# A change to a kernel

A Trainium2 kernel in raw Bass. Each change is traced through the code before it is run; then its result is given, and at the end why.

## The inputs

From the reference program:

~~~python
D_MODEL = 1024
BATCH = 1
SEQ = 1024
DEPTH = 1
DEC_BATCH = 8
DEC_SEQ = 8
PAST_LEN = 8192
PAGE_SIZE = 128
RW_HEAD = 64
RW_HEADS = D_MODEL // 128
RW_DIM = RW_HEADS * RW_HEAD
RW_DECAY_LORA = 64
RW_A_LORA = 64
RW_GATE_LORA = 128
RW_LN_EPS = 64e-5
RW_COLS = 3 * RW_DIM + RW_DECAY_LORA + RW_A_LORA + RW_GATE_LORA
SSM_DIM = D_MODEL
SSM_HEAD = 64
SSM_HEADS = SSM_DIM // SSM_HEAD
SSM_GROUPS = 2
SSM_STATE = 128
SSM_CONV = 4
SSM_CHUNK = 128
SSM_CONV_DIM = SSM_DIM + 2 * SSM_GROUPS * SSM_STATE
SSM_COLS = SSM_DIM + SSM_CONV_DIM + SSM_HEADS
GATE_COLS = 2 * D_MODEL
IN_COLS = RW_COLS + SSM_COLS + GATE_COLS
PEER_HEADS = 8
PEER_NKEYS = 128
PEER_EXPERTS = PEER_NKEYS * PEER_NKEYS
PEER_TOPK = 16
PEER_DKEY = 256
PEER_BLOCK = 128
NORM_EPS = 1e-6
kernel_name = 'rwkv7_mamba2_peer_hybrid_step'
~~~

The reference program's inputs, by name, type and shape:

~~~text
x_prompt: float32 [1, 1024, 1024]
x_sample: float32 [8, 8, 1024]
c_prompt: float32 [1, 1024]
c_sample: float32 [8, 1024]
state_shift: float32 [1, 8, 1024]
state_wkv: float32 [1, 8, 8, 64, 64]
state_conv: float32 [1, 8, 3, 1536]
state_ssm: float32 [1, 8, 16, 64, 128]
w_ada: float32 [1, 1024, 6144]
b_ada: float32 [1, 6144]
norm1_g: float32 [1, 1024]
w_in: float32 [1, 1024, 6416]
rw_mu: float32 [1, 1792]
rw_w0: float32 [1, 512]
rw_w2: float32 [1, 64, 512]
rw_a0: float32 [1, 512]
rw_a2: float32 [1, 64, 512]
rw_g2: float32 [1, 128, 512]
rw_k_k: float32 [1, 512]
rw_k_a: float32 [1, 512]
rw_r_k: float32 [1, 8, 64]
rw_ln_w: float32 [1, 512]
rw_ln_b: float32 [1, 512]
ssm_conv_w: float32 [1, 4, 1536]
ssm_conv_b: float32 [1, 1536]
ssm_dt_bias: float32 [1, 16]
ssm_A_log: float32 [1, 16]
ssm_D: float32 [1, 16]
ssm_norm_w: float32 [1, 1024]
w_pa: float32 [1, 512, 1024]
w_pb: float32 [1, 1024, 1024]
w_out: float32 [1, 1024, 1024]
norm2_g: float32 [1, 1024]
peer_wq: float32 [1, 1024, 2048]
peer_keys: float32 [1, 8, 2, 128, 128]
peer_u: float32 [1, 16384, 1024]
peer_v: float32 [1, 16384, 1024]
final_g: float32 [1024]
w_ada_f: float32 [1024, 2048]
b_ada_f: float32 [2048]
~~~

## The kernel

This version passes the check below. Parts that the changes do not touch are left out, as marked.

~~~python
from contextlib import ExitStack
import numpy as np
import concourse.bass as bass
from concourse import mybir
F32 = mybir.dt.float32
F32R = mybir.dt.float32r
I32 = mybir.dt.int32
U32 = mybir.dt.uint32
ALU = mybir.AluOpType
ACT = mybir.ActivationFunctionType
AX = mybir.AxisListType
P = 128
D = 1024
KC = D // P
SEQ = 1024
NSEQ, DSEQ = 8, 8
T = SEQ + NSEQ * DSEQ
TX = 1 + SEQ + NSEQ * (DSEQ + 1)
TXE = TX + TX % 2
NCOND = 1 + NSEQ
RH, RD = 8, 64
RDIM = RH * RD
NPAIR = RDIM // P
SH, SD, SG, SN = 16, 64, 2, 128
# ... lines 25 to 27 left out
RW_TILES = 14
PROJ_TILES = 50
XBC_TILES = 12
XBC0, RW0, Z0, GATE0, DT0 = 0, 12, 26, 34, 50
CL = 64
# ... lines 33 to 36 left out
PH, NK, TOPK = 8, 128, 16
# ... lines 38 to 53 left out
COPY_STRAIGHT, COPY_LOOP, COPY_CHUNK = 1, 2, 3
# ... lines 55 to 59 left out
        self.sem, self.steps, self.n, self.lead = sem, list(steps), len(steps), lead
# ... lines 61 to 70 left out
    def now(self, step, r):
        return r * self.n + (self.n * self.lead + self.steps.index(step) + 1)
# ... lines 73 to 82 left out
def banked(ps):
    return flat(ps[:, :, :])[:, BANKED_AT:BANKED_AT + T]
class Core:
    def __init__(self, nc, ctx, io):
        self.nc, self.ctx, self.io, self.sems, self.old = nc, ctx, io, [], []
    def sem(self, name):
        self.sems.append(self.nc.alloc_semaphore(name=name))
        return self.sems[-1]
    def retire(self, *living):
        self.old += [s_ for s_ in self.sems if s_ not in living]
        self.sems = list(living)
# ... lines 94 to 96 left out
    def twin(self, name, shape, at=None):
        if at is None:
            at = self.nc.sbuf_base - 4 * int(np.prod(shape[1:]))
        return self.nc.alloc_sbuf_tensor_at(name, shape, dtype=F32R, offset=at)
    def lasting(self, name, shape, dt=F32):
        return self.ctx.enter_context(self.nc.sbuf_tensor(name, shape, dt))
ADA_FIRST = 16
ADA_STEP = (64 - ADA_FIRST) // NCH
def scale_gain(k, at, g):
# ... lines 106 to 114 stand in the diff
        ce = sb("ce", [P, KC, NCOND])
        w = [sb(f"ada_w{i}", [P, KC, 512]) for i in range(2)]
# ... lines 117 to 128 stand in the diff
        s_par = k.sem("params_loaded")
        s_w = [k.sem(f"ada_w{i}_loaded") for i in range(2)]
        s_x = [k.sem(f"x{i}_loaded") for i in range(4)]
# ... lines 132 to 135 left out
        s_mm = k.sem("ada_matmul_done")
        s_mod = k.sem("ada_mod_done")
        s_row = k.sem("ada_row_copied")
        s_turn = k.sem("ada_row_turned")
# ... lines 140 to 146 left out
        s_last = k.sem("shift_out_gathered")
        k.s_shift_out = k.sem("shift_out_stored")
        N1 = Progress(k.sem("norm1_scaled"), "prompt", "samples")
        MO = Progress(k.sem("norm1_modulated"), "prompt", "samples_scaled", "samples")
        s_h, s_l = k.sem("xe_high_made"), k.sem("xe_low_made")
        G = ADA_FIRST // 4
        with nc.Block() as block:
            @block.sync
            def _(sp):
                def weights(g):
                    if g >= 2:
                        sp.wait_ge(s_mm, g - 1)
                    sp.dma_start(w[g % 2][:, :, :], io["w_ada"][g]).then_inc(s_w[g % 2], 16)
# ... lines 160 to 171 stand in the diff
            def _(act):
                act.wait_ge(s_c, 16)
                nc.scalar.activation(ce[:, :, :], cT[:, :, :], ACT.Exp, scale=-1.0).then_inc(s_exp, 1)
                def row_copy(g):
                    act.wait_ge(s_mm, g + 1)
                    if g >= 2:
                        act.wait_ge(s_turn, g - 1)
                    nc.scalar.activation(row[g % 2][:, :], ps[g % 2][0:NCOND, :], ACT.Copy).then_inc(s_row, 1)
                act.wait_ge(s_xs, 16)
                for kc in range(KC):
                    act.wait_ge(s_x[kc // 2], 16)
# ... lines 183 to 185 left out
                    nc.scalar.activation(sq[:, kc % 2, SEQ:T], xs[:, kc, :], ACT.Square).then_inc(s_sq, 1)
# ... lines 187 to 189 left out
                nc.scalar.activation(rstd[:, :], psn[:, 0:T], ACT.Ln, scale=1.0 / D, bias=k.const[:, 0:1]).then_inc(s_r, 1)
# ... lines 191 to 193 left out
                    row_copy(g)
                act.wait_ge(s_pad, KC + 2)
# ... lines 196 to 201 stand in the diff
                nc.gpsimd.memset(k.ones[:, :], 1.0).then_inc(s_const, 1)
                nc.gpsimd.memset(k.pairones[:, :], 0.0).then_inc(s_const, 1)
# ... lines 204 to 214 left out
                nc.gpsimd.memset(xe[:, :, 0:1], 0.0).then_inc(s_pad, 1)
                nc.gpsimd.memset(xe[:, :, TX:TXE], 0.0).then_inc(s_pad, 1)
                make_masks(k, pool, s_mask)
# ... lines 218 to 226 stand in the diff
                    pe.wait_ge(s_w[g % 2], 16 * (g // 2 + 1))
                    if g >= 2:
                        pe.wait_ge(s_row, g - 1)
                    for kc in range(KC):
                        mm = nc.tensor.matmul(ps[g % 2][0:NCOND, :], cT[:, kc, :], w[g % 2][:, kc, :],
                                              start=kc == 0, stop=kc == KC - 1)
                    mm.then_inc(s_mm, 1)
                def turn(g):
                    pe.wait_ge(s_row, g + 1)
                    if g >= 2:
                        pe.wait_ge(s_mod, g - 1)
                    for m in range(4):
                        mm = nc.tensor.matmul(pst[g % 2][:, m * NCOND:(m + 1) * NCOND], row[g % 2][:, m * P:(m + 1) * P],
                                              k.ident[0:NCOND, 0:NCOND], start=True, stop=True)
                    mm.then_inc(s_turn, 1)
# ... lines 242 to 245 left out
                turn(0)
                pe.wait_ge(s_add, KC - 1)
                for a, b in TOK_CHUNKS_BANKED:
                    mm = nc.tensor.matmul(psn[:, a:b], k.ones[:, :], total[:, a:b], start=True, stop=True)
                mm.then_inc(s_sum, 1)
                for g in range(2, G):
# ... lines 252 to 257 stand in the diff
                dve.wait_ge(s_exp, 1)
                v.tensor_scalar(ce[:, :, :], ce[:, :, :], 1.0, None, ALU.add).then_inc(s_silu, 1)
# ... lines 260 to 263 left out
                for kc in range(1, KC):
# ... lines 265 to 267 left out
                    v.tensor_tensor(total[:, :], sq[:, 0, :] if kc == 1 else total[:, :], sq[:, kc % 2, :], ALU.add).then_inc(s_add, 1)
# ... lines 269 to 321 left out
LOOP_A = 6
A_TILES = XBC_TILES + RW_TILES
# ... lines 324 to 337 left out
class Projection:
    def __init__(self, k, ctx, xh, xl):
        nc = k.nc
        self.k, self.xh, self.xl = k, xh, xl
        sb = lambda n, s, dt=F32: ctx.enter_context(nc.sbuf_tensor(n, s, dt))
        self.w = [sb(f"in_w{i}", [P, KC, P]) for i in range(2)]
        self.wh, self.wl = ([sb(f"in_w_{n}{i}", [P, KC, P], F32R) for i in range(2)] for n in ("high", "low"))
        self.wdt = sb("in_wdt", [P, KC, SH])
        self.wdth, self.wdtl = (sb(f"in_wdt_{n}", [P, KC, SH], F32R) for n in ("high", "low"))
        self.out = [sb(f"in_out{i}", [P, TX]) for i in range(2)]
        self.ps = ctx.enter_context(nc.psum_tensor("in_ps", [P, 5, 512], F32))
        self.s_w = [k.sem(f"in_w{i}_loaded") for i in range(2)]
        self.s_wdt = k.sem("in_wdt_loaded")
        self.s_high = k.sem("in_w_high_made")
        self.s_low = k.sem("in_w_low_made")
        self.s_mm = k.sem("in_tile_multiplied")
        self.s_ev = k.sem("in_tile_evacuated")
# ... lines 355 to 382 stand in the diff
        self.products(self.wh[parity], self.wl[parity], P, parity, (0, 1))
        pe.wait_ge(self.s_ev, t + 2)
        self.products(self.wh[parity], self.wl[parity], P, parity, (2,)).then_inc(self.s_mm, 1)
    def out_of_psum(self, cols, parity):
        ac = self.k.nc.scalar
        n = EXT_CHUNKS[1][1]
        big = flat(self.ps[0:cols, 2 * parity:2 * parity + 2, :])[:, 0:n]
        ac.activation(self.out[parity][0:cols, 0:n], big, ACT.Copy)
        rest = self.ps[0:cols, 4, 256 * parity:256 * parity + TX - n]
        return ac.activation(self.out[parity][0:cols, n:TX], rest, ACT.Copy)
    def evac(self, act, t, parity, earlier):
        act.wait_ge(self.s_mm, t + 1)
        if not isinstance(earlier, int) or earlier:
            act.wait_ge(self.s_st[parity], 16 * earlier)
        self.out_of_psum(P, parity).then_inc(self.s_ev, 1)
# ... lines 398 to 403 stand in the diff
            pool.wait_ge(self.s_w[parity], 16 * earlier + 16)
            pool.wait_ge(self.s_high, one)
            pool.reg_alu(one, one, 1, ALU.max)
            self.split(pool, self.w[parity], self.wh[parity], self.wl[parity], t + 1)
        def store(t, parity):
            pool.wait_ge(self.s_ev, t + 3)
# ... lines 410 to 417 stand in the diff
            for parity in range(2):
                t = 2 * r + parity
                pool.wait_ge(self.s_mm, t + 1)
                split(t + 2, parity, r + 1)
                store(t, parity)
        for t in (PROJ_TILES - 2, PROJ_TILES - 1):
            store(t, t % 2)
        for t in (PROJ_TILES - 2, PROJ_TILES - 1):
# ... lines 426 to 435 stand in the diff
        SIZE = 3 * TX + 13 * T
        arena = ctx.enter_context(nc.sbuf_tensor("pre_arena", [P, SIZE], F32))
# ... lines 438 to 440 left out
        new = c_.take(P, NXBC, NCOND, PADP)
        hp, neg_a = c_.take(SH, 2), c_.take(SH, 1)
        dx = c_.take(SH, TX)
        dkeep, dtx, ex, sq, poly = (c_.take(SH, T) for n in range(5))
# ... lines 445 to 458 left out
        s_dt = k.sem("dt_loaded")
# ... lines 460 to 466 left out
        s_rows_copied = k.sem("in_v_rows_copied")
# ... lines 468 to 470 left out
        s_lx = k.sem("rwp_lora_loaded")
        s_x = k.sem("rwp_x_loaded")
        s_w = k.sem("rwp_weights_loaded")
        s_st = k.sem("rwp_stored")
        s_rkeep = k.sem("rwp_keep_step")
        s_lora = k.sem("rwp_lora_step")
        PE = Progress(k.sem("rwp_pe"), "gate", "zw", "za", "norm", "bonus")
        AC = Progress(k.sem("rwp_act"), "gate", "sw", "a", "lam", "linv", "lprev", "ln", "rn")
        DV = Progress(k.sem("rwp_dve"), "sub", "mix", "kkr", "sq", "cs", "csx", "norm_floor", "am", "kp", "kk",
# ... lines 480 to 485 stand in the diff
                def conv_load(m):
                    pj.stored(sp, XBC0 + m)
                    if m >= 2:
                        sp.wait_ge(CD.sem, CD.now("silu", m - 2))
                        sp.wait_ge(CA.sem, CA.now("new", m - 2))
# ... lines 491 to 499 stand in the diff
                sp.dma_start(state, io["convT"]).then_inc(s_state, 16)
# ... lines 501 to 521 stand in the diff
                sp.dma_start(k.first_chunk, io["rwc"][0]).then_inc(k.s_first_chunk, 16)
# ... lines 523 to 529 stand in the diff
                g.memset(keep[:, :], 1.0).then_inc(s_rkeep, 1)
                pool.wait_ge(s_keep, 1)
                g.memset(dkeep[:, 0:SEQ].rearrange("p (c t) -> p c t", t=SL)[:, :, 0:1], 0.0).then_inc(s_keep, 1)
                g.memset(dkeep[:, SEQ:T].rearrange("p (c t) -> p c t", t=DSEQ)[:, :, 0:1], 0.0).then_inc(s_keep, 1)
                pool.wait_ge(s_rkeep, 1)
                g.memset(keep[:, 0:SEQ].rearrange("p (c t) -> p c t", t=CL)[:, :, 0:1], 0.0).then_inc(s_rkeep, 1)
                g.memset(keep[:, SEQ:T].rearrange("p (c t) -> p c t", t=DSEQ)[:, :, 0:1], 0.0).then_inc(s_rkeep, 1)
                pj.pool_side(pool)
                k.clear_retired()
# ... lines 539 to 545 stand in the diff
                        pj.tile(pe, LOOP_A * r + j, j % 2)
                for t in range(LOOP_A * A_ROUNDS, A_TILES):
                    pj.tile(pe, t, t % 2)
# ... lines 549 to 552 left out
                for r in range(B_ROUNDS):
# ... lines 554 to 567 left out
                            pe.wait_ge(DV.sem, DV.now("sq", r))
# ... lines 569 to 572 left out
                    for j in range(LOOP_A):
                        pj.tile(pe, LOOP_A * r + (A_TILES + j), j % 2)
                        pair_product(r, j)
            @block.scalar
            def _(act):
# ... lines 578 to 594 left out
                with act.Fori(0, NXBC // 2) as r:
                    for h in range(2):
# ... lines 597 to 611 left out
                        act.dma_start(io["xbc"][m][:, SEQ:T].rearrange("p (s t) -> p s t", s=NSEQ),
                                      conv_sample_view(sg[h])[:, :, 0:DSEQ]).then_inc(s_out[h], 16)
                act.wait_ge(s_rows, 2)
                act.dma_start(io["ssd_rows"], rows).then_inc(s_fin, 16)
                act.wait_ge(CA.sem, CA.now("new", NXBC - 1))
                act.dma_start(io["conv_out"], new).then_inc(s_fin, 16)
# ... lines 618 to 639 stand in the diff
                    load(r)
                    def evac(j):
                        pj.evac(act, LOOP_A * r + (A_TILES + j), j % 2, (LOOP_A // 2) * r + (A_TILES + j) // 2)
                    evac(0)
                    act.wait_ge(PE.sem, PE.now("gate", r))
                    ac.activation(gate, pa[:, 0:T], ACT.Copy).then_inc(*AC.inc("gate"))
                    evac(1)
                    act.wait_ge(s_w, 32)
                    act.wait_ge(PE.sem, PE.now("zw", r))
                    act.wait_ge(DV.sem, DV.now("mix", r))
# ... lines 650 to 659 left out
                    act.wait_ge(DV.sem, DV.now("norm_floor", r))
                    ac.activation(rn, rn, ACT.Ln).then_inc(*AC.inc("ln"))
# ... lines 662 to 678 stand in the diff
                v = nc.vector
                n = [0]
# ... lines 681 to 684 left out
                dve.wait_ge(s_dt, 32)
# ... lines 686 to 743 left out
                    v.tensor_tensor(rn, kk, kk, ALU.mult).then_inc(*DV.inc("sq"))
# ... lines 745 to 771 left out
                    v.tensor_tensor(o[3], kp, linv, ALU.mult).then_inc(*DV.inc("outs"))
# ... lines 773 to 819 left out
def in_turn(parts):
    parts = list(parts)
    while parts:
        parts = [p_ for p_ in parts if next(p_, "end") != "end"]
# ... lines 824 to 827 left out
    def __init__(self, k, ctx, tag, h, other=None):
        sb = lambda n, s: ctx.enter_context(k.nc.sbuf_tensor(f"{tag}_{n}{h}", s, F32))
# ... lines 830 to 836 left out
    nc, PE, AC, DV, h = k.nc, b.PE, b.AC, b.DV, ch.h
    ps = b.ps
# ... lines 839 to 878 left out
    nc, PE, AC, h = k.nc, b.PE, b.AC, ch.h
# ... lines 880 to 889 left out
    v, PE, DV, h = k.nc.vector, b.PE, b.DV, ch.h
# ... lines 891 to 916 left out
class RwBuffers:
    def __init__(self, k, ctx, tag, levels, chunks, after_pe, after_act, after_dve, sets=1):
        sb = lambda n, s: ctx.enter_context(k.nc.sbuf_tensor(f"{tag}_{n}", s, F32))
# ... lines 920 to 923 left out
        self.ps = ctx.enter_context(k.nc.psum_tensor(f"{tag}_ps", [P, 8, 512], F32))
        each = lambda steps: [f"{s}_{h}" for h in chunks for s in steps]
        self.PE = Progress(k.sem(f"{tag}_pe"), *in_turn_steps(chunks, ["mt", "m", "tok"], [["mx"], ["xmx"]], levels), *each(after_pe))
        self.AC = Progress(k.sem(f"{tag}_act"), *in_turn_steps(chunks, ["tok"], [["mx"]], levels), *each(after_act))
        self.DV = Progress(k.sem(f"{tag}_dve"), *in_turn_steps(chunks, ["mt", "t0", "xy0"], [["t", "xy"]], levels), *each(after_dve))
class RwSampleInput:
    def __init__(self, k, ctx):
        right = lambda n, s: ctx.enter_context(k.nc.sbuf_tensor(f"rws_{n}", s, F32, side="right"))
        self.k, self.in5, self.S = k, right("in", [P, 5, NPAIR, CL]), right("state", [P, NSEQ, NPAIR, CL])
        self.s_in = k.sem("rws_loaded")
    def load(self, eng):
        io = self.k.io
        eng.dma_start(self.in5[:, :, :, :], io["rwc"][NCH]).then_inc(self.s_in, 16)
        eng.dma_start(self.S[:, :, :, :], io["wkvT"].rearrange("s p a v -> p s a v")).then_inc(self.s_in, 16)
class SsdInput:
    def __init__(self, k, ctx, d, csb0):
        right = lambda n, s: ctx.enter_context(k.nc.sbuf_tensor(f"sp_{n}", s, F32, side="right"))
# ... lines 941 to 944 left out
        self.s_x = [k.sem(f"sp_in{i}_loaded") for i in range(3)]
# ... lines 946 to 958 left out
def phase_rw_prompt(k, rws, ssd):
    nc, io = k.nc, k.io
    BANK_Y, BANK_S, BANK_MOD = 0, 1, 2
    with ExitStack() as ctx:
        b = RwBuffers(k, ctx, "rwc", LEVELS, (0, 1), [], [], [], sets=2)
        PE, AC, DV = b.PE, b.AC, b.DV
# ... lines 965 to 968 left out
        sb = lambda n, s: ctx.enter_context(nc.sbuf_tensor(f"rwc_{n}", s, F32))
        in5 = [k.first_chunk] + [sb(f"in{i}", [P, 5, NPAIR, CL]) for i in range(1, 4)]
        S = sb("state", [P, NPAIR, CL])
        y = [sb(f"y{i}", [P, NPAIR, CL]) for i in range(2)]
        wa, wal = zip(*[(sb(f"ada{i}", [P, KC, ADA_STEP * P]), k.twin(f"rwc_ada_low{i}", [P, KC, ADA_STEP * P])) for i in range(2)])
        wah = [ctx.enter_context(nc.sbuf_tensor(f"rwc_ada_high{i}", [P, KC, ADA_STEP * P], F32R)) for i in range(2)]
# ... lines 975 to 981 left out
        s_rows_copied = k.sem("rwc_v_rows_copied")
        s_init = k.sem("rwc_state_zeroed")
        s_cond = k.sem("rwc_cond_split")
        s_ah = k.sem("rwc_ada_high_made")
        s_al = k.sem("rwc_ada_low_made")
# ... lines 987 to 998 left out
        with nc.Block() as block:
            @block.sync
            def _(sp):
# ... lines 1002 to 1037 left out
                sp.wait_ge(s_rows_copied, 16 * COPY_CHUNK * NCH)
            @block.gpsimd
            def _(pool):
                g = nc.gpsimd
                g.tensor_copy(cond[:, :, 0:NCOND], k.cT[:, :, :]).then_inc(s_cond, 1)
                g.tensor_tensor(fold[:, :], k.ident[0:2 * NCOND, 0:NCOND], k.ident[0:2 * NCOND, NCOND:2 * NCOND], ALU.add).then_inc(s_cond, 1)
                pool.wait_ge(s_cond, 2)
# ... lines 1045 to 1053 stand in the diff
            def _(pe):
                def state_part(r):
                    at = at_of(pe, r)
                    for h, ch in enumerate(b.sets[r % 2]):
                        x = in5[(2 * r + h) % 4]
                        rest = (nc.tensor.matmul(rowp, cond[:, kc, :], part[:, kc, :], start=kc == 0 and part is wah[h],
                                                 stop=kc == KC - 1 and part is wal[h])
                                for kc in range(KC) for part in (wah[h], wal[h]))
# ... lines 1062 to 1074 left out
                        at(DS, f"rhs_{h}")
                        for p_, rows in heads:
# ... lines 1077 to 1083 stand in the diff
                        else:
                            since(pe, DS, "mod_1", r - 1)
# ... lines 1086 to 1195 left out
def phase_rw_samples(k, rws):
    nc, io = k.nc, k.io
    levels = DSEQ.bit_length() - 1
    with ExitStack() as ctx:
# ... lines 1200 to 1202 left out
        PE, AC, DV = b.PE, b.AC, b.DV
        sb = lambda n, s: ctx.enter_context(nc.sbuf_tensor(f"rws_{n}", s, F32))
        in5, S, s_in = rws.in5, rws.S, rws.s_in
# ... lines 1206 to 1214 left out
        with nc.Block() as block:
# ... lines 1216 to 1265 left out
            def _(dve):
# ... lines 1267 to 1270 left out
                src = in5[:, 0:2, :, :].rearrange("p q a t -> p (q a) t").unsqueeze(2)
# ... lines 1272 to 1291 left out
def phase_ssd_prompt(k, ssd, smp, ob, d, z):
    nc, io = k.nc, k.io
    with ExitStack() as ctx:
        sb = lambda n, s: ctx.enter_context(nc.sbuf_tensor(f"sp_{n}", s, F32))
        two = lambda n, s: [sb(f"{n}{i}", s) for i in range(2)]
        inx, rows, csb, s_x, s_in = ssd.inx, ssd.rows, ssd.csb, ssd.s_x, ssd.s_in
# ... lines 1298 to 1305 left out
        S = sb("state", [P, SH, SD])
        ps = ctx.enter_context(nc.psum_tensor("sp_ps", [P, 8, 512], F32))
# ... lines 1308 to 1456 left out
    def load(self, eng):
        io = self.k.io
        eng.dma_start(self.inx[:, :, :], io["xbc"][:, :, SEQ:T].rearrange("a p t -> p a t")).then_inc(self.s_in, 16)
        eng.dma_start(self.rows[:, :, :], io["ssd_rows"][:, :, SEQ:T]).then_inc(self.s_in, 16)
        one_row = io["ssd_rows"][:, 1:2, SEQ:T].rearrange("h o t -> o h t")
        eng.dma_start(self.csb[:, :, :], bc(one_row, [P, SH, NSEQ * DSEQ])).then_inc(self.s_in, 16)
# ... lines 1463 to 1465 left out
        self.wa, self.wal = k.lasting("mg_wa0", [P, NPAIR, P]), k.twin("mg_wa0_rounded", [P, NPAIR, P])
        self.wb, self.wbl = k.lasting("mg_wb0", [P, KC, P]), k.twin("mg_wb0_rounded", [P, KC, P])
        self.s_w = k.sem("mg_w0_loaded")
    def load(self, eng, m, wa, wb, sem):
        eng.dma_start(wa[:, :, :], self.k.io["w_pa"][m]).then_inc(sem, 16)
        eng.dma_start(wb[:, :, :], self.k.io["w_pb"][m]).then_inc(sem, 16)
# ... lines 1472 to 1477 left out
def phase_ssd_samples_and_post(k, smp, oa, ob, d, z, mw):
    nc, io = k.nc, k.io
    L = NSEQ * DSEQ
    GT = KC // SG
    with ExitStack() as ctx:
        sb = lambda n, s: ctx.enter_context(nc.sbuf_tensor(f"ss_{n}", s, F32))
        inx, rows, csb = smp.inx, smp.rows, smp.csb
        y, gate, bonus = ([sb(f"{n}{i}", [P, T]) for i in range(2)] for n in ("y", "gate", "bonus"))
        S = sb("state", [P, NSEQ, SH, SD])
# ... lines 1487 to 1492 left out
        sq, rs = [arena[:, i * T:(i + 1) * T] for i in range(2)], arena[:, 2 * T:3 * T]
# ... lines 1494 to 1498 left out
        ps = ctx.enter_context(nc.psum_tensor("ss_ps", [P, 2, 512], F32))
# ... lines 1500 to 1515 left out
        PE = Progress(k.sem("ss_pe"), "col", "bc", "x", "y")
        AC = Progress(k.sem("ss_act"), "excs", "col", "btok", "dec")
        DV = Progress(k.sem("ss_dve"), "cb", "x", "diff", "end", "ce", "xd", "w", "skip")
# ... lines 1519 to 1565 left out
                    pe.wait_ge(RA.sem, RA.done("sq", p_))
                    product(ps_rw, k.pairones[:, :], rw_rs, True, True).then_inc(*RP.inc("var"))
                def total(i):
                    pe.wait_ge(SQ.sem, SQ.done("sq", i))
# ... lines 1570 to 1803 left out
    nc, io = k.nc, k.io
# ... lines 1805 to 1807 left out
        sb = lambda n, s, dt=F32: ctx.enter_context(nc.sbuf_tensor(f"mg_{n}", s, dt))
# ... lines 1809 to 1811 left out
        wa, wal = zip((mw.wa, mw.wal), both("wa1", [P, NPAIR, P]))
        wb, wbl = zip((mw.wb, mw.wbl), both("wb1", [P, KC, P]))
        wah = [sb(f"wa_high{i}", [P, NPAIR, P], F32R) for i in range(2)]
# ... lines 1815 to 1821 left out
        sq, total, tmp = [oa[:, i, :] for i in range(2)], oa[:, 2, :], oa[:, 3, :]
        ps = [ctx.enter_context(nc.psum_tensor(f"mg_ps{i}", [P, 3, 512], F32)) for i in range(2)]
        pf = [banked(p_) for p_ in ps]
        s_w = [mw.s_w, k.sem("mg_w1_loaded")]
# ... lines 1826 to 1833 left out
        s_x = [k.sem(f"mg_x{i}_loaded") for i in range(2)]
# ... lines 1835 to 1840 left out
        PE = Progress(k.sem("mg_pe"), "a", "b")
        AC = Progress(k.sem("mg_act"), "ga", "gb")
        DV = Progress(k.sem("mg_dve"), "a", "b", "sum")
# ... lines 1844 to 2041 left out
    nc, io = k.nc, k.io
    NQ = 2 * PH
    with ExitStack() as ctx:
        sb = lambda n, s: ctx.enter_context(nc.sbuf_tensor(f"sc_{n}", s, F32))
        w, wh, wl = early.u, early.uh, early.ul
# ... lines 2047 to 2054 left out
        s_w = [k.sem(f"sc_w{i}_loaded") for i in range(2)]
# ... lines 2056 to 2066 left out
        parts = (("gathered", xg, slice(0, TG), slice(0, TG)), ("dense", xd, slice(0, DP), slice(TG, SEQ)),
                 ("samples", xd, slice(DP, TD), slice(SEQ, T)))
        DV = Progress(k.sem("sc_dve"), "max1", "idx1", "rep1", "max2", "idx2")
# ... lines 2070 to 2132 left out
                def split(i):
                    act.wait_ge(s_w[i % 2], 16 * (i // 2 + 1))
                    if i >= 2:
                        act.wait_ge(s_q, i - 1)
                    nc.scalar.activation(wh[i % 2][:, :, :], w[i % 2][:, :, :], ACT.Copy).then_inc(s_wh, 1)
# ... lines 2138 to 2172 left out
                def split(i):
                    dve.wait_ge(s_wh, i + 1)
                    v.tensor_tensor(wl[i % 2][:, :, :], w[i % 2][:, :, :], wh[i % 2][:, :, :].bitcast(F32), ALU.subtract).then_inc(s_wl, 1)
# ... lines 2176 to 2241 left out
    for n, (w, half, kc) in enumerate(passes):
# ... lines 2243 to 2248 left out
        self.s_st = [k.sem(f"eg_act{i}_stored") for i in range(2)]
# ... lines 2250 to 2254 left out
        sb = lambda n, dt=F32: ctx.enter_context(self.k.nc.sbuf_tensor(f"eg_{n}", [P, KC, P], dt))
# ... lines 2256 to 2260 left out
        sb = lambda n, s, dt=F32: ctx.enter_context(self.k.nc.sbuf_tensor(f"eg_{n}", s, dt))
# ... lines 2262 to 2270 left out
    def banks(self, ctx, tag, count=RING):
        ps = [ctx.enter_context(self.k.nc.psum_tensor(f"{tag}_psa{i}", [P, 512], F32)) for i in range(count)]
        self.ps = [ps[i % count] for i in range(self.RING)]
    def exists(self, g):
        return not isinstance(g, int) or g < self.count + 2
    def load(self, sp, g, par):
        if isinstance(g, int):
            g %= self.count
        sp.dma_start(self.u[par % 2][:, :, :], self.k.io["u"][g]).then_inc(self.s_u[par % 2], 16)
# ... lines 2280 to 2312 left out
    def products(self, pe, g, par):
        pe.wait_ge(self.UL.sem, self.UL.now("all", g))
        pe.wait_ge(self.GE.sem, self.GE.earlier("all", self.RING, g))
        for mm in group_products(self.k.nc, self.ps[par], self.uh[par], self.ul[par], self.x, 0, TG):
            last = mm
            yield
        last.then_inc(*self.PU.inc("all"))
# ... lines 2320 to 2334 left out
        sb = lambda n, s, dt=F32: ctx.enter_context(nc.sbuf_tensor(f"tk_{n}", s, dt))
# ... lines 2336 to 2348 left out
        ps = [ctx.enter_context(nc.psum_tensor(f"tk_ps{i}", [P, 512], F32)) for i in range(2)]
# ... lines 2350 to 2352 left out
        PE = Progress(k.sem("tk_pe"), "turned")
# ... lines 2354 to 2510 left out
def phase_spread(k, early, selT):
    nc, io = k.nc, k.io
# ... lines 2513 to 2519 left out
    with ExitStack() as ctx:
        sb = lambda n, s, dt=F32: ctx.enter_context(nc.sbuf_tensor(f"wt_{n}", s, dt))
# ... lines 2522 to 2526 left out
        ps = ctx.enter_context(nc.psum_tensor("wt_ps", [P, BANKS, BATCH, NK], F32))
# ... lines 2528 to 2531 left out
        s_st = [k.sem(f"wt_stored{i}") for i in range(2)]
# ... lines 2533 to 2535 left out
        PE = Progress(k.sem("wt_matmul"), *batches)
# ... lines 2537 to 2645 left out
def phase_experts(k, first, x, where, gates, acc, acc_tok):
    nc, io = k.nc, k.io
    with ExitStack() as ctx:
        sb = lambda n, s, dt=F32: ctx.enter_context(nc.sbuf_tensor(f"ex_{n}", s, dt))
# ... lines 2650 to 2669 left out
        outs = [f"d{n}" for n in range(KC)]
# ... lines 2671 to 2694 left out
        with nc.Block() as block:
            @block.sync
            def _(sp):
                def load(r, more=True):
                    for s in range(2):
                        if not more:
                            sp.sem_inc(s_u[s], 16)
                            continue
                        sp.wait_ge(UL.sem, UL.now(f"u{s}", r - 1))
                        sp.dma_start(u[s][:, :, :], io["u"][2 * r + s]).then_inc(s_u[s], 16)
                    for s in range(2):
                        if more:
                            sp.wait_ge(VL.sem, VL.now(f"v{s}", r - 1))
                        sp.dma_start(vt[s][:, :], io["v"][2 * r + s]).then_inc(s_v[s], 16)
                    for s in range(2):
                        if more:
                            sp.wait_ge(MU.sem, MU.now(f"w{s}", r - 1))
                        grp = 2 * r + s
                        sl = slice(grp, grp + 1) if isinstance(grp, int) else bass.ds(grp, 1)
                        sp.dma_start(g[s][:, :, :], io["weights"][:, :, sl, :].rearrange("b p e t -> p b (e t)")).then_inc(s_g[s], 16)
# ... lines 2715 to 2718 left out
            def _(pool):
# ... lines 2720 to 2723 left out
                def turn(r, par):
                    pool.wait_ge(s_zero, one)
                    pool.reg_alu(one, one, 1, ALU.max)
                    pool.wait_ge(SX.sem, SX.earlier(f"x{NSLOT - 1}", 2, r))
                    nc.gpsimd.tensor_copy(here[par][:, :, :], where[:, :, bass.ds(SLOTS * r, SLOTS)]).then_inc(s_here, 1)
                    pool.wait_ge(s_here, r + 1)
                    pool.reg_alu(one, one, 1, ALU.max)
                    for i in range(NSLOT):
                        j, t = divmod(i, GTILES)
                        pool.wait_ge(SX.sem, SX.before(f"x{i}", r))
                        pool.reg_alu(one, one, 1, ALU.max)
                        pool.indirect_dma_start(rows[i][:, :], None, table, index(here[par][:, t, j:j + 1]),
                                                element_offset=ROW_RUNS[t][0]).then_inc(s_row[i], 16)
# ... lines 2737 to 2807 left out
            def _(dve):
                v = nc.vector
                subtract = lambda out, in0, in1: v.tensor_tensor(out, in0, in1, ALU.subtract)
# ... lines 2811 to 2898 left out
def phase_final(k, acc, acc_tok):
    nc, io = k.nc, k.io
    with ExitStack() as ctx:
        sb = lambda n, s: ctx.enter_context(nc.sbuf_tensor(f"fin_{n}", s, F32))
        x, y, tmp = sb("x", [P, KC, T]), sb("y", [P, KC, T]), sb("tmp", [P, NSEQ * DSEQ])
        sq, rstd = sb("sq", [P, 2, T]), sb("rstd", [P, T])
        turned = [ctx.enter_context(nc.psum_tensor(f"fin_turn{i}", [P, TG], F32)) for i in range(2)]
        pf = banked(ctx.enter_context(nc.psum_tensor("fin_ps", [P, 3, 512], F32)))
        s_x = [k.sem(f"fin_x1_{m}_loaded") for m in range(KC)]
# ... lines 2908 to 2915 left out
        s_st = k.sem("fin_stored")
        smp = lambda ap: ap.rearrange("p (s t) -> p s t", s=NSEQ)
        with nc.Block() as block:
# ... lines 2919 to 2928 left out
            def _(pe):
                def turn(m):
                    if m >= 2:
                        pe.wait_ge(s_res, 4 * (m - 1))
                    for t in range(GTILES):
                        mm = nc.tensor.transpose(turned[m % 2][:, t * P:(t + 1) * P], acc_tok[:, t, m * P:(m + 1) * P], k.ident[:, :])
                    mm.then_inc(s_turn, 1)
# ... lines 2936 to 2991 left out
def program(nc, io):
    with ExitStack() as ctx:
# ... lines 2994 to 3007 left out
        with ExitStack() as until_merge:
# ... lines 3009 to 3019 left out
            k.shift_out = k.lasting("shift_out", [P, KC, NCOND])
            first_ctx = ExitStack()
# ... lines 3022 to 3031 stand in the diff
            k.s_z = [k.sem(f"ssd_z{i}_loaded") for i in range(2)]
            k.s_rw_in = [k.sem(f"ro_in{i}_loaded") for i in range(2)]
            ssd_ctx = ExitStack()
            ssd = SsdInput(k, ssd_ctx, d, csb0)
            with ExitStack() as rws_ctx:
# ... lines 3037 to 3042 left out
            with nc.sbuf_tensor("ssd_z", [P, KC, T], F32) as z:
# ... lines 3044 to 3049 left out
            rstd = until_scores.enter_context(nc.sbuf_tensor("norm2_rstd", [P, T], F32, side="right"))
            with nc.sbuf_tensor("mg_oa_high", [P, NPAIR, T], F32, side="right") as xa:
# ... lines 3052 to 3054 left out
        with ExitStack() as mixer:
# ... lines 3056 to 3061 left out
            with nc.sbuf_tensor("x_gathered_high", [P, KC, TG], F32R) as xgh, \
                    nc.sbuf_tensor("x_gathered_low", [P, KC, TG], F32R) as xgl:
                xg = [xgh, xgl]
                with nc.sbuf_tensor("selT", [P, 3, TD], F32) as selT:
                    early.buffers(early_ctx, xg)
                    with nc.sbuf_tensor("val", [P, NTILE, 2 * PH, TOPK], F32) as val, \
                            nc.sbuf_tensor("idx", [P, NTILE, 2 * PH, TOPK], U32) as idx:
# ... lines 3069 to 3085 left out
def _arrays(x):
# ... lines 3087 to 3092 left out
    wa = np.concatenate([f("w_ada")[0], f("w_ada_f")], axis=1)
# ... lines 3094 to 3156 left out
~~~

## The check

Each version is built for the chip and then run in the instruction-level simulator with its race detector on. The run must end, and the outputs must be finite and agree with the reference within bounds. A version can fail by a data race, a semaphore race, a deadlock, NaN or inf, wrong values, a read of memory that it has not written, or a refusal by the build. The simulator fills memory that was never written with NaN and refuses most reads of bytes that still belong to an earlier tile.

## Change 1, to the kernel above

~~~diff
--- before.py
+++ after.py
@@ -106,9 +106,10 @@
     return k.nc.vector.scalar_tensor_tensor(out=k.mod[:, at:at + 8, :], in0=k.mod[:, at:at + 8, :], scalar=1.0,
                                             in1=bc(k.par[:, PCOLS[g]].unsqueeze(2), [P, 8, NCOND]),
                                             op0=ALU.add, op1=ALU.mult)
-def phase_start(k, xh, xl):
+def phase_start(k, pj, low_at):
     nc, io = k.nc, k.io
     NSMP = NSEQ * DSEQ
+    xh, xl = pj.xh, pj.xl
     with ExitStack() as ctx:
         sb = lambda n, s, dt=F32: ctx.enter_context(nc.sbuf_tensor(n, s, dt))
         cT = k.cT
@@ -117,12 +118,12 @@
         row = [sb(f"ada_row{i}", [NCOND, 512]) for i in range(2)]
         xe = sb("xe", [P, KC, TXE])
         xs = sb("x_samples", [P, KC, NSMP])
-        sq = sb("norm1_sq", [P, 2, T])
-        total = sb("norm1_sq_sum", [P, T])
+        sq = nc.alloc_sbuf_tensor_at("norm1_sq", [P, 2, T], dtype=F32, offset=low_at)
+        total = nc.alloc_sbuf_tensor_at("norm1_sq_sum", [P, T], dtype=F32, offset=low_at + 8 * T)
         rstd = sb("norm1_rstd", [P, T])
         ps = [ctx.enter_context(nc.psum_tensor(f"ada_ps{i}", [P, 512], F32)) for i in range(2)]
-        pst = [ctx.enter_context(nc.psum_tensor(f"ada_pst{i}", [P, 512], F32)) for i in range(2)]
-        psn = banked(ctx.enter_context(nc.psum_tensor("norm1_ps", [P, 3, 512], F32)))
+        pst = [pj.ps[:, 3 + i, :] for i in range(2)]
+        psn = banked(pj.ps[:, 0:3, :])
         smp = lambda kc: xe[:, kc, 1 + SEQ:TX].rearrange("p (s t) -> p s t", s=NSEQ)
         smp_in = lambda kc: xs[:, kc, :].rearrange("p (s t) -> p s t", s=NSEQ)
         s_c = k.sem("cond_loaded")
@@ -160,12 +161,14 @@
                 sp.dma_start(cT[:, :, :], io["cT"]).then_inc(s_c, 16)
                 sp.dma_start(k.par[:, :], io["params"]).then_inc(s_par, 16)
                 weights(0)
+                sp.dma_start(pj.wdt[:, :, :], io["w_dt"]).then_inc(pj.s_wdt, 16)
                 sp.dma_start(xs[:, :, :], io["xT"][:, :, SEQ:T]).then_inc(s_xs, 16)
                 for i in range(4):
                     sp.dma_start(xe[:, 2 * i:2 * i + 2, 1:1 + SEQ], io["xT"][:, 2 * i:2 * i + 2, 0:SEQ]).then_inc(s_x[i], 16)
                 sp.dma_start(k.shift_sb[:, :, :], io["shiftT"]).then_inc(s_sh, 16)
                 for g in range(1, G):
                     weights(g)
+                pj.load(sp, 0, 0)
                 sp.wait_ge(s_last, 2)
                 sp.dma_start(io["shift_out"], k.shift_out[:, :, :]).then_inc(k.s_shift_out, 16)
             @block.scalar
@@ -196,6 +199,8 @@
                 for kc in range(KC):
                     act.wait_ge(MO.sem, MO.done("samples", kc))
                     nc.scalar.activation(xh[:, kc, :], xe[:, kc, :], ACT.Copy).then_inc(s_h, 1)
+                nc.scalar.activation(k.shift_out[:, :, 0:1], xe[:, :, SEQ:SEQ + 1], ACT.Copy).then_inc(s_last, 1)
+                nc.scalar.activation(k.shift_out[:, :, 1:NCOND], xe[:, :, 1 + SEQ + DSEQ:TX:DSEQ + 1], ACT.Copy).then_inc(s_last, 1)
             @block.gpsimd
             def _(pool):
                 nc.gpsimd.memset(k.ident[:, :], 0.0).then_inc(s_const, 1)
@@ -218,9 +223,9 @@
                 pool.wait_ge(s_sh, 16)
                 for kc in range(KC):
                     nc.gpsimd.tensor_copy(smp(kc)[:, :, 0], k.shift_sb[:, kc, :]).then_inc(s_pad, 1)
+                pj.first_split(pool)
                 pool.wait_ge(MO.sem, MO.done("samples", KC - 1))
-                nc.gpsimd.tensor_copy(k.shift_out[:, :, 0:1], xe[:, :, SEQ:SEQ + 1]).then_inc(s_last, 1)
-                nc.gpsimd.tensor_copy(k.shift_out[:, :, 1:NCOND], xe[:, :, 1 + SEQ + DSEQ:TX:DSEQ + 1]).then_inc(s_last, 1)
+                pj.second_split(pool)
             @block.tensor
             def _(pe):
                 def group(g):
@@ -252,6 +257,7 @@
                     group(g)
                     turn(g - 1)
                 turn(G - 1)
+                pj.dt_product(pe, lambda kc: pe.wait_ge(s_l, kc + 1))
             @block.vector
             def _(dve):
                 v = nc.vector
@@ -355,28 +361,33 @@
         self.s_st = [k.sem(f"in_stored{i}") for i in range(2)]
         self.s_dt = k.sem("in_dt_step")
         self.s_dtst = k.sem("in_dt_stored")
+        self.sems = [*self.s_w, self.s_wdt, self.s_high, self.s_low, self.s_mm, self.s_ev, *self.s_st, self.s_dt, self.s_dtst]
     def stored(self, eng, t):
         eng.wait_ge(self.s_st[t % 2], 16 * (t // 2 + 1))
     def load(self, sp, t, slot):
+        if isinstance(t, int) and RW0 <= t < A_TILES:
+            t = RW0 + (t - RW0 - 2) % RW_TILES
         sp.dma_start(self.w[slot][:, :, :], self.k.io["w_in"][t]).then_inc(self.s_w[slot], 16)
     def split(self, pool, raw, high, low, count):
         g = self.k.nc.gpsimd
         g.tensor_copy(high[:, :, :], raw[:, :, :]).then_inc(self.s_high, 1)
         pool.wait_ge(self.s_high, count + 1)
         g.tensor_tensor(low[:, :, :], raw[:, :, :], high[:, :, :].bitcast(F32), ALU.subtract).then_inc(self.s_low, 1)
-    def products(self, wh, wl, cols, parity, parts):
+    def products(self, wh, wl, cols, parity, parts, ready=None):
         def at(part):
             a, b = EXT_CHUNKS[part]
             return self.ps[0:cols, 4, 256 * parity:256 * parity + b - a] if part == 2 else self.ps[0:cols, 2 * parity + part, 0:b - a]
         passes = [(w, x, kc) for kc in range(KC) for w, x in ((wh, self.xh), (wh, self.xl), (wl, self.xh))]
         for n, (w, x, kc) in enumerate(passes):
+            if ready and n % 3 == 0:
+                ready(kc)
             for part in parts:
                 a, b = EXT_CHUNKS[part]
                 mm = self.k.nc.tensor.matmul(at(part), w[:, kc, :], x[:, kc, a:b], start=n == 0, stop=n == len(passes) - 1)
         return mm
-    def dt_product(self, pe):
+    def dt_product(self, pe, ready):
         pe.wait_ge(self.s_low, 1)
-        self.products(self.wdth, self.wdtl, SH, 1, (0, 1, 2)).then_inc(self.s_dt, 1)
+        self.products(self.wdth, self.wdtl, SH, 1, (0, 1, 2), ready).then_inc(self.s_dt, 1)
     def tile(self, pe, t, parity):
         pe.wait_ge(self.s_low, t + 2)
         pe.wait_ge(self.s_ev, t + 1)
@@ -398,6 +409,9 @@
     def first_split(self, pool):
         pool.wait_ge(self.s_wdt, 16)
         self.split(pool, self.wdt, self.wdth, self.wdtl, 0)
+    def second_split(self, pool):
+        pool.wait_ge(self.s_w[0], 16)
+        self.split(pool, self.w[0], self.wh[0], self.wl[0], 1)
     def pool_side(self, pool):
         io = self.k.io
         def split(t, parity, earlier):
@@ -410,8 +424,7 @@
             pool.dma_start(io["proj"][t], self.out[parity][:, :]).then_inc(self.s_st[parity], 16)
         one = pool.alloc_register("in_one")
         pool.reg_mov(one, 1)
-        for t in range(2):
-            split(t, t, 0)
+        split(1, 1, 0)
         pool.wait_ge(self.s_dt, 2)
         pool.dma_start(io["proj"][DT0, 0:SH, :], self.out[1][0:SH, :]).then_inc(self.s_dtst, 16)
         with pool.Fori(0, PROJ_TILES // 2 - 1) as r:
@@ -426,10 +439,9 @@
             self.stored(pool, t)
 def copy_rows(k, eng, g, sem):
     eng.dma_start(k.io["expert_rows"][g][:, ROW_V:ROW_V + D], k.io["v"][g]).then_inc(sem, 16)
-def phase_inputs(k, xh, xl):
+def phase_inputs(k, pj):
     nc, io = k.nc, k.io
     with ExitStack() as ctx:
-        pj = Projection(k, ctx, xh, xl)
         keep = ctx.enter_context(nc.sbuf_tensor("pre_keep", [P, T], F32))
         rp = ctx.enter_context(nc.sbuf_tensor("rwp_rp", [P, NPAIR * 8], F32))
         lw = ctx.enter_context(nc.sbuf_tensor("rwp_lw", [P, NPAIR, 2, P], F32))
@@ -480,6 +492,9 @@
                       "b", "rk", "ends", "outs", "bonus")
         NST = 7
         c = EXP_NEG_HALF
+        def store_chunks(eng, r, n, src):
+            eng.dma_start(io["rwc"][:, :, n, r, :].rearrange("c p t -> p c t"),
+                          src.rearrange("p (c t) -> p c t", t=CL)).then_inc(s_st, 16)
         with nc.Block() as block:
             @block.sync
             def _(sp):
@@ -491,9 +506,7 @@
                     sp.dma_start(e[m % 2][:, PADP:PADP + SEQ], io["proj"][XBC0 + m, :, 1:1 + SEQ]).then_inc(s_in[m % 2], 16)
                     src = io["proj"][XBC0 + m, :, 1 + SEQ:TX].rearrange("p (s t) -> p s t", s=NSEQ)
                     sp.dma_start(conv_sample_view(e[m % 2])[:, :, PADP:], src[:, :, 1:1 + DSEQ]).then_inc(s_in[m % 2], 16)
-                sp.dma_start(pj.wdt[:, :, :], io["w_dt"]).then_inc(pj.s_wdt, 16)
-                for t in range(2):
-                    pj.load(sp, t, t)
+                pj.load(sp, 1, 1)
                 sp.dma_start(hp, io["head_params"]).then_inc(s_dt, 16)
                 sp.dma_start(rp[:, :].rearrange("p (a n) -> p a n", n=8), io["rw_params"].rearrange("a p n -> p a n")).then_inc(s_w, 16)
                 sp.dma_start(lw[:, :, :, :], io["lora_w"].rearrange("a p q m -> p a q m")).then_inc(s_w, 16)
@@ -501,21 +514,28 @@
                 sp.wait_ge(pj.s_dtst, 16)
                 sp.dma_start(dx, io["proj"][DT0, 0:SH, :]).then_inc(s_dt, 16)
                 LAG = 3
-                STRAIGHT = XBC_TILES + LAG + 1
+                STRAIGHT = A_TILES - 2
+                COPY_LATE = XBC_TILES + LAG + 1
                 for t in range(STRAIGHT):
                     sp.wait_ge(pj.s_low, t + 2)
                     pj.load(sp, t + 2, t % 2)
                     if LAG <= t < XBC_TILES + LAG:
                         conv_load(t - LAG)
-                    copy_rows(k, sp, t, s_rows_copied)
-                assert k.copied == STRAIGHT * COPY_STRAIGHT + (PROJ_TILES - 2 - STRAIGHT) * COPY_LOOP
+                    for i in range(COPY_STRAIGHT if t < COPY_LATE else COPY_LOOP):
+                        copy_rows(k, sp, t + max(0, t - COPY_LATE) + i, s_rows_copied)
+                assert k.copied == COPY_LATE * COPY_STRAIGHT + (PROJ_TILES - 2 - COPY_LATE) * COPY_LOOP
                 with sp.Fori(0, (PROJ_TILES - 2 - STRAIGHT) // 2) as r:
                     for j in range(2):
                         t = 2 * r + (STRAIGHT + j)
                         sp.wait_ge(pj.s_low, t + 2)
                         pj.load(sp, t + 2, j)
                         for i in range(COPY_LOOP):
-                            copy_rows(k, sp, 2 * COPY_LOOP * r + (STRAIGHT + COPY_LOOP * j + i), s_rows_copied)
+                            copy_rows(k, sp, 2 * COPY_LOOP * r + (2 * STRAIGHT - COPY_LATE + COPY_LOOP * j + i), s_rows_copied)
+                sp.wait_ge(DV.sem, DV.now("mix", NPAIR - 1))
+                store_chunks(sp, NPAIR - 1, 4, q[:, 2, :])
+                sp.wait_ge(DV.sem, DV.now("outs", NPAIR - 1))
+                for n in range(2):
+                    store_chunks(sp, NPAIR - 1, n, o[n])
                 sp.wait_ge(s_rows_copied, 16 * k.copied)
                 sp.wait_ge(k.s_shift_out, 16)
                 sp.wait_ge(s_st, 16 * NST * NPAIR + 16 * NST)
@@ -523,7 +543,6 @@
             @block.gpsimd
             def _(pool):
                 g = nc.gpsimd
-                pj.first_split(pool)
                 g.memset(dkeep, 1.0).then_inc(s_keep, 1)
                 for i in range(2):
                     g.memset(e[i][:, 0:PADP], 0.0).then_inc(s_pad, 1)
@@ -539,7 +558,6 @@
             @block.tensor
             def _(pe):
                 PE.credit(pe)
-                pj.dt_product(pe)
                 pe.wait_ge(pj.s_dt, 2)
                 with pe.Fori(0, A_ROUNDS) as r:
                     for j in range(LOOP_A):
@@ -618,22 +636,21 @@
                 act.wait_ge(s_fin, 32)
                 for h in range(2):
                     act.wait_ge(s_out[h], 32 * (NXBC // 2) + 32)
+                for i in range(2):
+                    pj.stored(act, RW0 + i)
+                    act.dma_start(x[:, i, :], io["proj"][RW0 + i]).then_inc(s_lx, 16)
                 with act.Fori(0, (A_TILES - NXBC) // 2 - 1) as r:
                     for h in range(2):
                         pj.evac(act, 2 * r + (NXBC + 2 + h), h, r + (NXBC // 2 + 1))
-                for t in range(A_TILES - 2, A_TILES):
-                    pj.stored(act, t)
-                for i in range(2):
-                    act.dma_start(x[:, i, :], io["proj"][RW0 + 12 + i]).then_inc(s_lx, 16)
                 def load(r):
                     for i in range(3):
-                        act.dma_start(x[:, i, :], io["proj"][RW0 + 4 * i + r]).then_inc(s_x, 16)
+                        act.dma_start(x[:, i, :], io["proj"][RW0 + 2 + 4 * i + r]).then_inc(s_x, 16)
                 AC.credit(act)
                 act.sem_inc(s_st, 16 * NST)
                 act.wait_ge(s_lora, 2)
                 ac.activation(lora[0:64, 0, :], lora[0:64, 0, :], ACT.Tanh).then_inc(s_lora, 1)
                 ac.activation(lora[:, 1, :], lora[:, 1, :], ACT.Sigmoid).then_inc(s_lora, 1)
-                with act.Fori(0, NPAIR) as r:
+                def turn(r, last):
                     act.wait_ge(DV.sem, DV.before("bonus", r))
                     act.wait_ge(AC.sem, AC.before("rn", r))
                     act.wait_ge(s_st, 16 * NST * r + 16 * NST)
@@ -662,17 +679,19 @@
                     act.wait_ge(AC.sem, AC.now("ln", r))
                     ac.activation(rn, rn, ACT.Exp, scale=-0.5).then_inc(*AC.inc("rn"))
                     evac(4)
-                    act.wait_ge(DV.sem, DV.now("outs", r))
-                    for n in range(4):
-                        act.dma_start(io["rwc"][:, :, n, r, :].rearrange("c p t -> p c t"),
-                                      o[n].rearrange("p (c t) -> p c t", t=CL)).then_inc(s_st, 16)
-                    act.dma_start(io["rwc"][:, :, 4, r, :].rearrange("c p t -> p c t"),
-                                  q[:, 2, :].rearrange("p (c t) -> p c t", t=CL)).then_inc(s_st, 16)
                     act.wait_ge(AC.sem, AC.now("gate", r))
                     act.dma_start(io["rw_gate"][r], gate).then_inc(s_st, 16)
+                    act.wait_ge(DV.sem, DV.now("outs", r))
+                    for n in range(2 if last else 0, 4):
+                        store_chunks(act, r, n, o[n])
+                    if not last:
+                        store_chunks(act, r, 4, q[:, 2, :])
                     act.wait_ge(DV.sem, DV.now("bonus", r))
                     act.dma_start(io["rw_bonus"][r], bonus).then_inc(s_st, 16)
                     evac(5)
+                with act.Fori(0, NPAIR - 1) as r:
+                    turn(r, False)
+                turn(NPAIR - 1, True)
                 act.wait_ge(s_st, 16 * NST * NPAIR + 16 * NST)
             @block.vector
             def _(dve):
@@ -1045,9 +1064,12 @@
                 g.tensor_tensor(cond[:, :, NCOND:2 * NCOND], k.cT[:, :, :], cond[:, :, 0:NCOND].bitcast(F32), ALU.subtract).then_inc(s_cond, 1)
                 for c in range(NCH):
                     pool.wait_ge(s_wa[c % 2], 16 * (c // 2) + 16)
-                    g.tensor_copy(wah[c % 2][:, :, :], wa[c % 2][:, :, :]).then_inc(s_ah, 1)
-                    pool.wait_ge(s_ah, c + 1)
-                    g.tensor_tensor(wal[c % 2][:, :, :], wa[c % 2][:, :, :], wah[c % 2][:, :, :].bitcast(F32), ALU.subtract).then_inc(s_al, 1)
+                    for kc in range(KC):
+                        g.tensor_copy(wah[c % 2][:, kc, :], wa[c % 2][:, kc, :]).then_inc(s_ah, 1)
+                    for kc in range(KC):
+                        pool.wait_ge(s_ah, KC * c + kc + 1)
+                        g.tensor_tensor(wal[c % 2][:, kc, :], wa[c % 2][:, kc, :], wah[c % 2][:, kc, :].bitcast(F32),
+                                        ALU.subtract).then_inc(s_al, 1)
                     if c == 1:
                         k.clear_retired()
             @block.tensor
@@ -1077,7 +1099,7 @@
                             mm = nc.tensor.matmul(four(BANK_U)[rows, p_, :], ch.xy[rows, p_, 1, :], b.rhs[rows, p_, :],
                                                   start=True, stop=True)
                         mm.then_inc(*PS.inc(f"u_{h}"))
-                        pe.wait_ge(s_al, 2 * r + h + 1)
+                        pe.wait_ge(s_al, KC * (2 * r + h + 1))
                         pe.wait_ge(s_cond, 3)
                         if h:
                             at(DS, "mod_0")
@@ -3022,10 +3044,13 @@
             csb0 = first_ctx.enter_context(nc.sbuf_tensor("sp_cs_all0", [P, SH, SL], F32, side="right"))
             k.first_chunk = csb0[:, :, :].rearrange("p h l -> p (h l)")[:, 0:5 * NPAIR * CL].rearrange("p (q a t) -> p q a t", q=5, a=NPAIR)
             k.s_first_chunk = k.sem("rwc_in0_loaded")
-            with nc.sbuf_tensor("xe_high", [P, KC, TXE], F32R) as xh, nc.sbuf_tensor("xe_low", [P, KC, TXE], F32R) as xl:
-                phase_start(k, xh, xl)
-                k.retire(k.s_first_chunk, k.s_shift_out)
-                phase_inputs(k, xh, xl)
+            with nc.sbuf_tensor("xe_high", [P, KC, TXE], F32R) as xh, nc.sbuf_tensor("xe_low", [P, KC, TXE], F32R) as xl, \
+                    ExitStack() as pj_ctx:
+                low_at = nc.sbuf_base - 4 * KC * TXE
+                pj = Projection(k, pj_ctx, xh, xl)
+                phase_start(k, pj, low_at)
+                k.retire(k.s_first_chunk, k.s_shift_out, *pj.sems)
+                phase_inputs(k, pj)
             k.retire(k.s_first_chunk)
             d = k.lasting("ssd_d", [P, KC])
             k.s_d = k.sem("ssd_d_loaded")
~~~

### Trace

1. Hunks in diff order.
- `phase_start` takes `pj`, `low_at`. `norm1_sq` and `norm1_sq_sum` are placed at `low_at`; `pst` becomes banks 3 and 4 of `pj.ps`, `psn` banks 0 to 2.
- Sync in the start phase also loads `pj.wdt` and tile 0 (`pj.w[0]`).
- The `shift_out` copies move from pool to scalar (`s_last`); pool does `first_split` and `second_split`; PE runs `dt_product` with waits on `s_l`.
- `Projection`: `sems` list, remapped `load`, `ready` hook, `second_split`, one split less in `pool_side`.
- `phase_inputs`: `store_chunks`, STRAIGHT 24, split copy counts, tail stores on sync, lora load earlier, `proj` indices shifted by 2, last turn peeled.
- `phase_rw_prompt`: ada split per kc, `s_ah`/`s_al` counted by KC.
- `program`: `pj` built before `phase_start`, its semaphores kept alive.

2. Where is `low_at`? It is `nc.sbuf_base - 4 * KC * TXE`, taken after `xe_low` and before `Projection`. TX = 1 + 1024 + 72 = 1097, TXE = 1098, so `xe_low` is 35136 bytes and `low_at` is its start. The squares take 8*1088 = 8704 bytes and the sum 4352, total 13056, inside `xe_low` and below its row 3. The offset of the sum is `low_at + 8 * T`, exactly after the squares.

3. Can the first `xl` write overtake a read of `total`? `total` is read by the `psn` matmuls, which end in `s_sum`. Scalar's Ln reads `psn`, `rstd` follows, N1 and MO follow, scalar waits `MO.done("samples", kc)` before writing `xh`, and the low part subtracts `xh`. The squares are read only by the adds that precede `s_sum`. The value chain puts every old access before the new one. The exact DVE waits are left out.

4. PSUM. `pj.ps` is 5 banks plus `ada_ps` 2: seven of eight. `dt_product` uses parity 1: banks 2, 3 and bank 4 from column 256, partitions 0 to 15. Could DVE still be reading turn 2 (bank 3) or turn 3 (bank 4)? PE first passes `ready(0)`, `s_l >= 1`. That increment needs modulated xe, which needs the gain over eight mod tiles and the shift. G = 4, so 16 tiles are used; with the gain in tiles 8 to 15 the chain covers turn 3 directly, otherwise it rests on DVE order in lines left out. Bank 2 was read by Ln, upstream of `rstd`. No printed line shows a conflict. `dt_product`'s groups are one per bank, so each `start` there clears the bits of no other open group.

5. `ready` runs at n = 0, 3, ..., 21 with kc = 0..7, waiting `s_l >= kc + 1`. `s_h` is incremented once per kc; `s_l` increments are left out, and eight of them match. `xh` for that kc is ordered through the subtraction.

6. Split counts. `first_split`: s_high 1, waits 1, s_low 1. `second_split`: s_high 2, waits 2, s_low 2. `split(1, 1, 0)`: count 2, waits 3, s_low 3. In the pool loop tile 2 waits `s_w[0] >= 32`, after loads 0 and 2. Load 2 waits `s_low >= 2`, after tile 0 is split, so no two loads share a semaphore in flight. `pj.load(sp, 0, 0)` sits after `weights(3)`, whose wait `s_mm >= 2` needs neither pool split. No cycle.

7. Scalar `shift_out`: scalar has waited `MO.done("samples", 7)` in the loop above, the same wait pool used. The strided slice 1033:1097:9 gives 8 columns for NCOND - 1 = 8. Sync waits `s_last >= 2`; two increments remain. SBUF to SBUF is legal on ScalarE.

8. Semaphores: the kept list holds two s_w, s_wdt, s_high, s_low, s_mm, s_ev, two s_st, s_dt, s_dtst, which is every one printed in the class. None is missing. They retire after `phase_inputs`.

9. Space in the start phase: `pj` = 6*4096 + 3*512 + 8776 = 34888; xh+xl 70272; xe 35136; ada_w 32768; rows 4096; xs 2048; rstd 4352; ce 288. Sum 183848, plus 8192 for csb0 and small constants. Usable is about 208 KiB = 212992. The masks are left out, so the total cannot be closed, but about 20 KB is left for them and the constants.

10. Load remap: position 12 -> 12 + (-2 % 14) = 24, 13 -> 25, 14 -> 12, 25 -> 23. Loads of positions 2 to 25 all come from the straight loop (t = 0..23), where t is an int. The Fori has (48 - 24)/2 = 12 trips, loads 26 to 49. Stores go by position, so lora lies at `RW0 + i`, and r, k, v tiles at `RW0 + 2 + 4 * i + r`: both readers agree.

11. Row copies: t < 16 gives 0..15; t = 16 gives 16, 17; t = 23 gives 30, 31. Fori start 2*24 - 16 = 32; last r = 11 ends at 44 + 32 + 2 + 1 = 79. Total 80 = 16 + 32*2, the old count.

12. Removed waits `stored(24)`, `stored(25)`: does `load(r)` read before storage? The evac loop runs 6 trips; at r = 5 it waits `s_st >= 16*12`, so tiles up to 23 are stored. Turn 0 reads 14, 18, 22; turn 1 reads 15, 19, 23. Turn 2 reads 24, and `evac(0)` of turn 0 has waited 16*13, storing 24; `evac(1)` does so for 25, read in turn 3. Closed.

13. Does the early `stored(act, 12/13)` block? It wants 112 on each store semaphore. Store 13 needs splits 14 and 15, loads 14 and 15, and evac 13. Sync reaches load 15 after `conv_load(9)`, whose waits name finished conv steps. None needs evac 14. Writing `x` there follows `s_fin >= 32`, all `s_out` and `CA.now("new", 11)`; the removed waits concerned only projection stores, so no conv ordering is lost.

14. Last turn: scalar issues gate, o[2], o[3], bonus (4), sync issues q, o[0], o[1] (3): seven, NST. Can sync's increments satisfy scalar's `s_st >= 448` wrongly? Sync waits DV mix of turn 3, which needs `load(3)`, issued after that wait passed. Closed. Is q[:, 2, :] final at mix? It was stored unchanged at outs before; the mix lines are left out, and v has no later step by name. o[0], o[1] wait outs. The gate store has its own `AC.now("gate", r)`. Integer r = 3 gives evac tiles 44 to 49, earlier 22 to 24: legal. Left-out lines of the turn must accept an int.

15. Ada split: `s_ah` waits 8c + kc + 1, after the copy of that kc, so `wal` overwriting `wa` in place is ordered behind its read. PE waits 8(2r + h + 1), all eight parts of chunk 2r + h. Reloading `wa` must wait for PE, since `wal` shares its bytes; that wait is left out.

16. No fault is established. The riskiest new access is `dt_product` into banks 3 and 4 in the start phase, closed by `ready(kc)` waiting `s_l`; next is `x` loading without `stored(24)`, closed by the evac waits. The forecast is a pass, with residual risk in left-out DVE lines.

Verdict before the run: it passes the check (chance of passing: 81 in 100).

### Result

The version passed the check. It also gave the right result on a Trainium2 chip.

## Why change 1 passed

A near version failed with a data race:

~~~text
PsumBankConflict: PSUM bank conflict (core 0): DVE READ(ada_pst) and the earlier PE WRITE(ada_pst) both use PSUM bank 7, partitions 0-31, and nothing orders them: the earlier instruction is PE instruction #35 and engine DVE is only synchronized with PE instructions through #23.
Prior Instruction I-468 :  PE Matmult out=[dt.float32@ada_pst_set+283:[[512, 128], [1, 9]]] in=[dt.float32@ident_set:[[128, 9], [1, 9]], dt.float32@ada_row1_set+384:[[512, 9], [1, 128]]] start_tensor_calc=True stop_tensor_calc=True tile_size=(32, 128) tile_position=(0, 0)  update:S[ada_row_turned]++1
[cut]
~~~

From that version to this one:

~~~diff
--- before.py
+++ after.py
@@ -123,6 +123,5 @@
         rstd = sb("norm1_rstd", [P, T])
         ps = [ctx.enter_context(nc.psum_tensor(f"ada_ps{i}", [P, 512], F32)) for i in range(2)]
-        pst_both = ctx.enter_context(nc.psum_tensor("ada_pst", [P, 2, 256], F32))
-        pst = [pst_both[:, i, :] for i in range(2)]
+        pst = [pj.ps[:, 3 + i, :] for i in range(2)]
         psn = banked(pj.ps[:, 0:3, :])
         smp = lambda kc: xe[:, kc, 1 + SEQ:TX].rearrange("p (s t) -> p s t", s=NSEQ)
~~~

It holds because `pst = [pj.ps[:, 3 + i, :] for i in range(2)]` gives the two turn tiles a bank each, 3 and 4.

`turn(g)` waits for `s_mod` only `if g >= 2`, and then for `g - 1`. So `turn(1)` may write while DVE reads the result of `turn(0)`. That double buffering is sound only if the tiles lie in different banks.

The near version packed both into `ada_pst`, [P, 2, 256]: 2048 bytes per partition, one bank. The message names that bank, 7, and a write at `ada_pst_set+283`, which is 256 + 27: tile 1, `m` = 3, from `ada_row1`. PE #35 and the DVE limit #23 fit `turn(1)` against the read of turn 0, if both first groups precede `turn(0)` and the norm takes three matmuls. The order of those lines is partly left out, so this pairing is likely.

Disjoint columns do not help. The PSUM page of the Trainium skill puts the hazard at bank × 32-partition quadrant, and the message reports it for partitions 0-31. The page describes `PSUM_COLLISION`, status 1004, with damaged data on a real overlap; no chip run of the near version is shown.

Reusing `pj.ps` also reduces the total from 8 banks to 7. The later reuse by `dt_product` is held back by `pe.wait_ge(s_l, kc + 1)`.

The trace in hindsight. Step 4 carries the PSUM verdict: it counts seven banks, places the turn tiles in 3 and 4, and tests `dt_product` against late DVE reads. It never puts `turn(1)` beside the DVE read of turn 0, the pair on which the near version failed, so the main protection is stated as a placement but not argued. "No printed line shows a conflict" is true here.

Recounted and correct: 13056 bytes in `xe_low`, 183848 bytes, 80 row copies, the `16*13` waits, 448, and seven stores in the last turn.

Steps 3, 4, 5, 9, 14 and 15 rest partly on left-out lines: the DVE waits, the `s_l` increments, the masks, the mix step and the `wa` reload. The pass settles these for the checker, space included; the chip run shows a right result only.

To carry over. When double-buffered PSUM tiles are moved or packed, check that the two halves lie in different banks wherever one engine may write one half while another reads the other; disjoint columns of one bank and quadrant are not enough.
